# A change to a kernel

A Trainium2 kernel in raw Bass. Each change is traced through the code before it is run; then its result is given, and at the end why.

## The inputs

From the reference program:

~~~python
D_MODEL = 1024
BATCH = 1
SEQ = 512
DEPTH = 2
GRID_W = 64
CTX_LEN = 256
N_MIXERS = 3
DN_ALPHA = (2 * DEPTH) ** 0.25
DN_BETA = (8 * DEPTH) ** -0.25
LN_EPS = 1e-5
RK_HEAD = 64
RK_HEADS = D_MODEL // RK_HEAD
RK_DECAY_LORA = 64
RK_ICLR_LORA = 64
RK_GATE_LORA = 128
RK_DECAY_SCALE = math.exp(-0.5)
RK_GN_EPS = 64e-5
POOL_WINDOWS = (2, 4, 8, 16)
POOL_GROUP = D_MODEL // len(POOL_WINDOWS)
GDN_HEAD = 128
GDN_HEADS = D_MODEL // GDN_HEAD
GDN_CONV = 4
GDN_CHUNK = 64
GDN_NORM_EPS = 1e-6
GDN_IN = 4 * D_MODEL + 4 * GDN_HEADS
D_FF = 2816
N_EXPERTS = 8
TOP_K = 2
D_FF_EXPERT = 1408
N_RWKV_LAYERS = len(range(0, DEPTH, N_MIXERS))
N_POOL_LAYERS = len(range(1, DEPTH, N_MIXERS))
N_GDN_LAYERS = len(range(2, DEPTH, N_MIXERS))
N_DENSE_LAYERS = len(range(0, DEPTH, 2))
N_MOE_LAYERS = len(range(1, DEPTH, 2))
DEPTH_2 = 1
HEAD_DIM = 64
MIX_WIDTH = D_MODEL
WIDTH_A = MIX_WIDTH // 2
WIDTH_B = MIX_WIDTH - WIDTH_A
N_HEADS_A = WIDTH_A // HEAD_DIM
CONV_WIDTH = 3
def setup_inputs(seed=0):
    out = dict(first_inputs(seed))
    for name, value in second_inputs(seed + 1).items():
        if name != "x":
            out[name + "_2"] = value
    return out
def setup_inputs(seed=0):
    import zlib
    import numpy as np
    out = dict(_drawn_inputs(seed))
    spreads = {}
    factors = {'ctx': 5.675,
     'c_ctx': 5.844,
     'rk_w1': 3.408,
     'rk_w2': 3.507,
     'rk_k_k': 6.218,
     'rk_lnx_g': 3.09,
     'rk_lnx_b': 8.0,
     'moe_router_b': 5.662,
     'norm1_g_2': 3.198,
     'q_norm_a_2': 8.0,
     'k_norm_a_2': 8.0,
     'q_norm_b_2': 8.0,
     'k_norm_b_2': 8.0,
     'lambda_q1_2': 3.799,
     'lambda_k1_2': 3.555,
     'lambda_q2_2': 4.277,
     'lambda_k2_2': 3.64,
     'conv_b_2': 5.056}
    for name, (base, spread) in spreads.items():
        noise = np.random.default_rng([zlib.crc32(name.encode()), seed]).standard_normal(out[name].shape)
        drawn = base * np.exp(spread * noise) if base else spread * noise
        out[name] = jnp.asarray(drawn.astype(out[name].dtype))
    for name, factor in factors.items():
        out[name] = (out[name] * factor).astype(out[name].dtype)
    return out
~~~

## The kernel

This version passes the check below. Parts that the changes do not touch are left out, as marked.

~~~python
from contextlib import ExitStack
import numpy as np
from concourse import mybir
from concourse.bass import AP, IndirectOffsetOnAxis, ds
F32 = mybir.dt.float32
I32 = mybir.dt.int32
F32R = mybir.dt.float32r
ALU = mybir.AluOpType
ACT = mybir.ActivationFunctionType
AX = mybir.AxisListType.X
P = 128
D = 1024
KT = D // P
SEQ = 512
CTX = 256
TOK = CTX + SEQ
# ... lines 17 to 33 left out
GRID_W = 64
CH = 64
NCH = TOK // CH
CCH = CTX // CH
SLOTS = 3
SLOT = FT * P
# ... lines 40 to 59 left out
    def __init__(self, sem, names, first=0):
        self.sem, self.names, self.next, self.first = sem, list(names), 0, first
        assert len(set(self.names)) == len(self.names)
    def at(self, name, it=0):
        return it * len(self.names) + self.names.index(name) + (1 + self.first)
# ... lines 65 to 68 left out
    def did(self, name):
        assert self.names[self.next % len(self.names)] == name, (name, self.names[self.next % len(self.names)])
        self.next += 1
        return self.sem, 1
class Ring:
    def __init__(self, nc, ctx):
        with nc.sbuf_tensor("w_ring_parts", [P, SLOTS * SLOT], F32R) as self.parts:
            pass
        self.all = ctx.enter_context(nc.sbuf_tensor("w_ring", [P, SLOTS * SLOT], F32))
# ... lines 78 to 82 left out
        self.split = [ctx.enter_context(nc.semaphore(f"w_split{s}")) for s in range(SLOTS)]
# ... lines 84 to 97 left out
        self.nc, self.ring, self.width = nc, ring, width
# ... lines 99 to 109 left out
        ring = self.ring
# ... lines 111 to 134 left out
        self.nc, self.ring, self.name, self.UP = kernel.nc, kernel.ring, name, up
# ... lines 136 to 146 left out
        n, at, width = self.where(item)
        before = item - 2
# ... lines 149 to 157 left out
        n, at, width = self.where(item)
# ... lines 159 to 161 left out
    def up(self, pe, ps, n, hi, lo, entered=None):
        ring, s, w_hi, w_lo = self.ring, n % SLOTS, self.hi[n % 2], self.lo[n % 2]
# ... lines 164 to 176 left out
        ring, n = self.ring, self.UP + c
# ... lines 178 to 200 left out
    def __init__(self, kernel, ctx, name, src, own, gamma, beta, layer, scale, shift, SQ, R, H, HH=None, HL=None):
        self.k, self.nc, self.src, self.own, self.SQ, self.R, self.H, self.HH, self.HL = kernel, kernel.nc, src, own, SQ, R, H, HH, HL
# ... lines 203 to 220 left out
        ps, src, SQ, mean = self.k.ps, self.src, self.SQ, self.k.con("mean")
# ... lines 222 to 238 left out
        S, dve_m, act_m = self.nc.scalar, self.dve_m, self.act_m
# ... lines 240 to 249 left out
        S, dve_m, act_m = self.nc.scalar, self.dve_m, self.act_m
# ... lines 251 to 263 left out
        V, SQ, R, src, own, dve_m, act_m, ps = (self.nc.vector, self.SQ, self.R, self.src, self.own, self.dve_m, self.act_m, self.k.ps)
# ... lines 265 to 286 left out
        dve.wait_ge(act_m.sem, act_m.at("root"))
# ... lines 288 to 290 left out
        V, R, src, own, dve_m, act_m = self.nc.vector, self.R, self.src, self.own, self.dve_m, self.act_m
# ... lines 292 to 308 left out
        self.k, self.nc, self.src, self.gamma, self.beta, self.SQ, self.R = kernel, kernel.nc, src, gamma, beta, SQ, R
# ... lines 310 to 320 left out
        ps, src, SQ, mean = self.k.ps, self.src, self.SQ, self.k.con("mean")
# ... lines 322 to 334 left out
        S, src, dve_m, act_m = self.nc.scalar, self.src, self.dve_m, self.act_m
# ... lines 336 to 346 left out
        V, src, SQ, R, ps, dve_m, act_m = self.nc.vector, self.src, self.SQ, self.R, self.k.ps, self.dve_m, self.act_m
# ... lines 348 to 355 left out
        dve.wait_ge(act_m.sem, act_m.at("root"))
# ... lines 357 to 382 left out
def project(pe, ring, ps, n, m_tiles, k_tiles, moving, width=BANK, between=None):
# ... lines 384 to 393 left out
class Kernel:
# ... lines 395 to 398 left out
    def sb(self, ctx, name, *shape):
        return ctx.enter_context(self.nc.sbuf_tensor("sb_" + name, [P, *shape], F32))
    def right(self, ctx, name):
        return ctx.enter_context(self.nc.sbuf_tensor("sb_" + name, [P, KT, SEQ], F32, side="right"))
    def before(self, name, *shape):
        with self.nc.sbuf_tensor(f"sb_{name}", [P, *shape], F32) as early:
            pass
        return early
    def shared(self, ctx, name, *shape):
        with self.nc.sbuf_tensor(f"sb_{name}", [P, *shape], F32) as whole:
            pass
        return whole, ctx.enter_context(self.nc.sbuf_tensor(f"sb_{name}_rest", [P, *shape], F32R))
    def marks(self, name, names, first=0):
        return Marks(self.sem(name), names, first)
    def sem(self, name):
        sem = self.nc.alloc_semaphore(name=name)
# ... lines 415 to 423 left out
    def con(self, name, i=0, n=P):
        a = CONST[name][0] + i
        return self.cst[:, a:a + n] if a < KEPT else self.masks[:, a - KEPT:a - KEPT + n]
# ... lines 427 to 439 left out
            self.ps = ctx.enter_context(nc.psum_tensor("ps", [P, 8, BANK], F32))
# ... lines 441 to 475 left out
    def opening(self, h, xx, xk, xv, xr, TW, TA, TG, s_wr, KV1, s_kst, XKL, XVL, XVH):
        nc, A, ring, ps, mod = self.nc, self.A, self.ring, self.ps, self.mod
        S, V, G = nc.scalar, nc.vector, nc.gpsimd
# ... lines 479 to 489 left out
        s_sum, s_k, s_v = self.sem("ada_summed"), self.sem("k_copied"), self.sem("v_copied")
# ... lines 491 to 498 left out
        with ExitStack() as st:
# ... lines 500 to 504 left out
            first = [ring.buf[s][:, 0:2048] for s in range(3)]
# ... lines 506 to 513 left out
            with nc.Block() as block:
# ... lines 515 to 664 left out
                def _(pool):
# ... lines 666 to 676 left out
                    for k in range(4, KT):
                        to, back = (CTX + GRID_W, CTX) if k < 6 else (CTX, CTX + GRID_W)
# ... lines 679 to 686 left out
                def _(dve):
# ... lines 688 to 703 left out
                    for k in range(4):
                        to, back = (slice(1, GRID_W), slice(0, GRID_W - 1)) if k < 2 else (slice(0, GRID_W - 1), slice(1, GRID_W))
# ... lines 706 to 746 left out
                    for c in range(KT):
# ... lines 748 to 756 left out
                        V.tensor_copy(KV[b][:, 1, :].rearrange("p (a n) -> p a n", a=2),
                                      ps[:, 4 * b + 2:4 * b + 4, 0:HALF]).then_inc(s_v, 1)
# ... lines 759 to 778 left out
    def pairs(self, TW, TA, TG, YG, xr, s_wr, s_kst):
        nc, A, ring, ps = self.nc, self.A, self.ring, self.ps
        V, S, G = nc.vector, nc.scalar, nc.gpsimd
        N, QUADS = KT, NCH // 4
        NG, LAST, H6, MASKS = N * QUADS, 4, TOK // 2, 12
        FRONT = ("score", "trans", "first", "X", "T", "turn")
# ... lines 785 to 789 left out
        def chunk_at(n, d):
            if d == 0:
                return n * CH
            return (CCH - 1 - n) * CH if n < CCH else (NCH - 1 - (n - CCH)) * CH
# ... lines 794 to 800 stand in the diff
        def front(g):
            p, q = divmod(g, QUADS)
            return p, [4 * q + i for i in range(4)]
        def quad(g):
            p, cur = front(g) if g < NG else (None, [])
            pp, prev = front(g - 1) if g else (None, [])
            out = []
            for i in range(4):
# ... lines 809 to 815 stand in the diff
                links += [[(pp, f"{x}{n}")] for x in "WU"] * (n % 4 > 0)
                links += [[(pp, f"Y{n}")] * lat(n) + [(pp, f"Z{n}")] * (n < NCH - 1)]
            turns = []
            for lev in range(LAST + 1):
                for head in "XT":
                    for n in cur:
                        out.append((p, f"{head}{lev}.{n}"))
                        if turns and (head == "X" or n % 4):
# ... lines 824 to 829 left out
        plan, turn = [], 0
        for x in main:
            if x in ("Gkq", "Pw1", "Pa0", "Pa1", "Pnorm", "Pg"):
                for n in range(turn, turn + 1 + (x in ("Pnorm", "Pg"))):
                    plan.append(("receptance", 0, n))
                turn = n + 1
            plan.append(("feature", 0, x))
        for p in range(N):
# ... lines 838 to 848 left out
            first, turn, stop = 4, len(quad(QUADS * p)), len(rec) - 12
            done = [0, 0]
            for i, x in enumerate(rec):
                for at, (side, lo, hi) in enumerate(((early, first, turn), (after, turn, stop))):
                    due = len(side) * min(max(i - lo, 0), hi - lo) // (hi - lo)
                    plan += side[done[at]:due]
                    done[at] = due
                plan.append(("rec", *x))
        plan += [("rec", *x) for x in quad(NG)] + [("output", N - 1, x) for x in outs]
        fronts = [x for kind, p, x in plan if kind == "rec" and p == 0 and x.rstrip("0123456789.") in FRONT]
        links = [x for kind, p, x in plan if kind == "rec" and p == 0 and x not in fronts]
        def following(names, table):
            return [y + x[len(x.rstrip("0123456789.")):] for x in names for y in table.get(x.rstrip("0123456789."), ())]
        pe_f = self.marks("front_pe", [x for x in fronts if x.rstrip("0123456789.") in ("score", "trans", "X", "T")])
# ... lines 863 to 869 stand in the diff
        f_pe, f_act, f_dve, f_pool = (self.marks("feat_" + e, [x[1:] for x in feats if x[0] == c])
                                      for e, c in (("pe", "P"), ("act", "A"), ("dve", "D"), ("pool", "G")))
        o_pe, o_act, o_dve, o_pool = (self.marks("out_" + e, [x[1:] for x in outs if x[0] == c])
                                      for e, c in (("pe", "P"), ("act", "A"), ("dve", "D"), ("pool", "G")))
        s_scan, s_mask, s_omka, s_diag = self.sem("scan_in"), self.sem("masks_in"), self.sem("one_minus_ka"), self.sem("masks_with_diagonal")
        s_kw, s_v, s_r2 = ([self.sem(f"{q}_in{u}") for u in range(2)] for q in ("k_w", "v", "r"))
        s_r, s_re, s_rst = self.sem("r_summed"), self.sem("r_copied"), [self.sem(f"r_stored{i}") for i in range(4)]
        with ExitStack() as st:
# ... lines 878 to 880 left out
            V2, BON, GT = self.sb(st, "v", 2, TOK), self.sb(st, "bon", 2, SEQ), self.sb(st, "g", 2, SEQ)
            SG, PI = (self.sb(st, n, 2, 2, TOK) for n in ("sg", "Pi"))
            EXFR = self.sb(st, "ex_and_FR", 6 * TOK + 4 * SEQ)
            EX = EXFR[:, 0:6 * TOK].rearrange("p (u d t) -> p u d t", u=3, d=2)
            FR2 = EXFR[:, 6 * TOK:6 * TOK + 4 * SEQ].rearrange("p (u d t) -> p u d t", u=2, d=2)
            PE2, OMKA = self.sb(st, "pend", 2, 2, NCH), self.sb(st, "omka", N)
            Y, YS, W2 = self.sb(st, "Y", 2, SEQ), self.sb(st, "ysum", 2, SEQ), self.sb(st, "w_pair", 2, 5 * P)
            Zb, Us = self.sb(st, "Z", 2, 2, CH), self.sb(st, "Us", 2, CH)
            mC, mL, mT = self.sb(st, "mask_score", 2, 4, CH), self.sb(st, "mask_level", 6, 2, CH), self.sb(st, "mask_turned", 2, CH)
            RB = self.sb(st, "r_rows", 4, SEQ)
# ... lines 891 to 897 stand in the diff
                return self.par[:, pair0 + 9 * p + i:pair0 + 9 * p + i + 1]
            def split(x):
                head = x.rstrip("0123456789.")
                rest = x[len(head):].split(".")
                return head, int(rest[-1]), int(rest[0])
            def place(p, n):
# ... lines 904 to 909 stand in the diff
                    def block(name, hh, n):
                        return A["consts"][hh, CONST[name][0]:CONST[name][1]].rearrange("p (a n) -> p a n", n=P)[:, 0:n, hh]
                    def loads(p):
# ... lines 913 to 916 left out
                        sp.dma_start(V2[:, u, :], kv[:, TOK:2 * TOK]).then_inc(s_v[u], 16)
# ... lines 918 to 930 left out
                    r_load(1)
                    for p in range(2, N):
# ... lines 933 to 939 stand in the diff
                    self.first_weights(sp, A["w_o"], 2 * KT * P)
                @block.gpsimd
                def _(pool):
                    def feature(x, p):
                        u = p % 2
                        k, r, ex, sg, Pi, v = k2[:, u, :], r2[:, u, :], EX[:, p % 3], SG[:, u], PI[:, u], V2[:, u, :]
                        def act(name):
                            pool.wait_ge(f_act.sem, f_act.at(name, p))
# ... lines 948 to 954 left out
                        if x == "ex0":
                            pool.wait_ge(f_dve.sem, f_dve.at("scan0.2", p))
                            if p >= 3:
                                pool.wait_ge(pe_c.sem, pe_c.at(f"W{NCH - 1}", p - 3))
# ... lines 959 to 985 left out
                        if x == "R":
                            act("P1")
                            act("rk")
                            if p >= 2:
                                pool.wait_ge(pe_c.sem, pe_c.at(f"Y{NCH - 1}", p - 2))
                            return G.tensor_tensor(FR2[:, u], cs[:, :, CTX:TOK], r.unsqueeze(1).broadcast_to([P, 2, SEQ]), ALU.mult)
                        if x == "kds":
                            pool.wait_ge(f_pe.sem, f_pe.at("norm", p))
# ... lines 994 to 997 left out
                    def output(x, p):
                        u = p % 2
                        def act(name):
                            pool.wait_ge(o_act.sem, o_act.at(name, p))
                        if x == "y":
                            pool.wait_ge(act_c.sem, act_c.at(f"Y{NCH - 1}", p))
# ... lines 1004 to 1015 left out
                    for kind, p, x in plan:
# ... lines 1017 to 1026 left out
                        head, n, lev = split(x)
                        s, i = place(p, n)
                        u = p % 2
                        if head == "score":
                            if p == 0 and n == 0:
                                pool.wait_ge(s_diag, 2)
                            pool.wait_ge(dve_f.sem, dve_f.at(f"LK{n}", p))
                            M = LK[:, s, i, :, 0, :]
# ... lines 1035 to 1040 left out
                def _(pe):
                    def feature(x, p):
                        u = p % 2
                        W = W2[:, u, :]
                        def act(name, q=p):
                            pe.wait_ge(f_act.sem, f_act.at(name, q))
                        def both(lhsT, src):
                            for b in range(2):
                                last = pe.matmul(ps[:, 6 + b, 0:H6], lhsT, src[:, b * H6:(b + 1) * H6], start=True, stop=True)
                            return last
# ... lines 1051 to 1057 stand in the diff
                            act("w0")
                            return both(W[:, P:2 * P], TW)
                        if x == "a0":
# ... lines 1061 to 1065 left out
                        if x == "norm":
                            act("a1")
                            act("sq")
                            return both(self.con("hsum"), t1)
                        if x == "g":
                            act("root")
# ... lines 1072 to 1087 stand in the diff
                        pe.wait_ge(o_act.sem, o_act.at("sq", p))
                        if p + 1 < N:
                            pe.wait_ge(f_dve.sem, f_dve.at("bonus", p + 1))
                        return pe.matmul(ps[:, 7, :], self.con("hmean"), YS[:, 0, :], start=True, stop=True)
                    for kind, p, x in plan:
                        if kind == "receptance":
                            w = ring.all[:, 2 * KT * P * (x // 2):2 * KT * P * (x // 2 + 1)]
# ... lines 1095 to 1103 left out
                        if kind == "feature":
                            if x[0] == "P":
                                feature(x[1:], p).then_inc(*f_pe.did(x[1:]))
                            continue
                        if kind == "output":
                            if x[0] == "P":
                                output(x[1:], p).then_inc(*o_pe.did(x[1:]))
                                if p == N - 1 and x == "Pvar":
                                    self.keep_warm(pe, 3, 7)
                            continue
                        head, n, lev = split(x)
                        if head in ("first", "turn"):
# ... lines 1116 to 1123 stand in the diff
                        if head == "score":
                            if n == 0:
                                pe.wait_ge(s_re, KT)
# ... lines 1127 to 1131 left out
                            if n >= 4:
                                pe.wait_ge(act_f.sem, act_f.at(f"t{LAST}.{n - 4}", p))
                            elif p:
                                pe.wait_ge(act_f.sem, act_f.at(f"t{LAST}.{n + 8}", p - 1))
                            for d in range(2):
                                for o, w in ((0, FB), (2, FK)):
                                    for hh in heads:
                                        to = 256 * d + o * CH
                                        src, out = FA[hh, d, at(d)], ps[hh, i, to:to + CH]
                                        if lat(n):
                                            r = FR[hh, d, chunk_at(n, d) - CTX:chunk_at(n, d) - CTX + CH]
                                            src = AP(src.tensor, src.offset, [src.ap[0], (r.offset - src.offset, 2), (1, CH)])
# ... lines 1144 to 1164 stand in the diff
                            else:
                                pe.wait_ge(dve_f.sem, dve_f.at(f"first{n}", p))
                            for d in range(2):
                                for hh in heads:
                                    last = pe.matmul(ps[hh, i, d * CH:(d + 1) * CH], M[hh, d, 0, :], tb[hh, d, 0, :],
                                                     start=True, stop=True)
                        elif head == "T":
                            pe.wait_ge(dve_f.sem, dve_f.at(f"x{lev}.{n}", p))
                            if lev:
                                pe.wait_ge(dve_f.sem, dve_f.at(f"turn{lev - 1}.{n}", p))
                            else:
                                pe.wait_ge(pool_f.sem, pool_f.at(f"firstT{n}", p))
                            for d in range(2):
                                to = 256 + d * CH
                                for hh in heads:
                                    w, src = (tb[hh, d, 1, :], x2[hh, d, :]) if lev < LAST else (x2[hh, d, :], tb[hh, d, 1, :])
                                    last = pe.matmul(ps[hh, i, to:to + CH], w, src, start=True, stop=True)
# ... lines 1182 to 1191 stand in the diff
                                                         start=False, stop=True)
                        elif head == "U":
                            pe.wait_ge(act_c.sem, act_c.at(f"W{n}", p))
                            for d in range(2):
                                to = 2 * P + d * CH
                                for hh in heads:
                                    last = pe.matmul(ps[hh, 5, to:to + CH], tb[hh, d, 1, :], Ws[hh, d, :], start=True, stop=True)
                        elif head == "Z":
                            pe.wait_ge(act_c.sem, act_c.at(f"U{n}", p))
# ... lines 1201 to 1218 stand in the diff
                                to = d * CH
                                c = chunk_at(n, d) - CTX
# ... lines 1221 to 1227 stand in the diff
                @block.scalar
                def _(act):
                    def feature(x, p):
                        u = p % 2
                        def pe(name):
                            act.wait_ge(f_pe.sem, f_pe.at(name, p))
                        if x in ("w0", "w1", "a0", "a1"):
# ... lines 1235 to 1241 stand in the diff
                            return S.activation(halves(dst), ps[:, 6:8, 0:H6], ACT.Sigmoid, bias=par("wa".index(x[0]) * 2 + d, p))
                        if x == "sq":
                            act.wait_ge(f_pool.sem, f_pool.at("kq", p))
                            if p:
                                act.wait_ge(f_pe.sem, f_pe.at("coef", p - 1))
                            return S.activation(t1[:, :], kq[:, :], ACT.Square)
                        if x == "root":
# ... lines 1249 to 1257 left out
                        if x == "rk":
                            act.wait_ge(s_r2[u], 16 * (p // 2 + 1))
                            act.wait_ge(f_dve.sem, f_dve.at("kkn", p))
                            return S.activation(kq[:, 0:SEQ], r2[:, u, :], ACT.Copy, scale=par(6, p))
                        if x == "g":
# ... lines 1263 to 1265 left out
                            return S.activation(GT[:, u], ps[:, 6, :], ACT.Copy)
                        if x == "Pe":
                            act.wait_ge(f_act.sem, f_act.at("P1", p))
                            if p >= 2:
# ... lines 1270 to 1275 stand in the diff
                            return S.activation(EX[:, p % 3, d, :], EX[:, p % 3, d, :], ACT.Exp, scale=-DECAY)
                        if x.startswith("Pi"):
                            return S.activation(PI[:, u, d, :], cs[:, d, :], ACT.Exp, scale=DECAY)
                        act.wait_ge(f_act.sem, f_act.at(f"Pi{d}", p))
# ... lines 1280 to 1289 left out
                    for kind, p, x in plan:
                        if kind == "receptance":
# ... lines 1292 to 1294 left out
                            S.activation(RB[:, x % 4, :], ps[:, x % 6, :], ACT.Copy).then_inc(s_re, 1)
# ... lines 1296 to 1298 left out
                        if kind == "feature":
                            if x[0] == "A":
                                feature(x[1:], p).then_inc(*f_act.did(x[1:]))
                            continue
                        if kind == "output":
                            if x[0] == "A":
                                output(x[1:], p).then_inc(*o_act.did(x[1:]))
                            continue
                        head, n, lev = split(x)
# ... lines 1308 to 1315 stand in the diff
                                         ACT.Copy).then_inc(*act_f.did("t" + x[1:]))
                        elif head == "W":
                            act.wait_ge(pe_c.sem, pe_c.at(x, p))
                            S.activation(Ws[:, :, :].rearrange("p d n -> p (d n)"), ps[:, 5, 0:P],
                                         ACT.Copy).then_inc(*act_c.did(x))
                        elif head == "U":
                            act.wait_ge(pe_c.sem, pe_c.at(x, p))
                            S.activation(Us[:, :, :].rearrange("p d n -> p (d n)"), ps[:, 5, 256:384], ACT.Copy,
                                         scale=-1.0).then_inc(*act_c.did(x))
                        elif head == "Y":
                            act.wait_ge(pe_c.sem, pe_c.at(x, p))
                            if n == CCH and p:
                                act.wait_ge(o_pool.sem, o_pool.at("y", p - 1))
                            to, step = chunk_at(n, 0) - CTX, SEQ + chunk_at(n, 1) - chunk_at(n, 0)
                            y = Y[:, 0, to:to + CH]
                            dst = AP(y.tensor, y.offset, [y.ap[0], (step, 2), (1, CH)])
                            S.activation(dst, ps[:, 4, 0:P].rearrange("p (d n) -> p d n", d=2),
                                         ACT.Copy).then_inc(*act_c.did(x))
                @block.vector
                def _(dve):
                    def feature(x, p):
                        u = p % 2
                        if x.startswith("scan"):
                            d, c = int(x[4]), int(x[6])
                            lo, hi = SC_CUTS[c]
                            if c == 0:
                                if p == 0:
                                    dve.wait_ge(s_scan, 16)
                                dve.wait_ge(f_act.sem, f_act.at(f"w{d}", p))
                                if p:
                                    dve.wait_ge(f_pool.sem, f_pool.at("R", p - 1))
                                    dve.wait_ge(f_act.sem, f_act.at("Pe", p - 1))
                            return V.tensor_tensor_scan(cs[:, d, lo:hi], scan[:, lo:hi], SG[:, u, d, lo:hi], 0.0,
                                                        ALU.mult, ALU.add)
                        if x.startswith("rec"):
                            lo, hi = REC_CUTS[int(x[3])]
                            dve.wait_ge(f_act.sem, f_act.at("root", p))
# ... lines 1353 to 1356 left out
                        dve.wait_ge(f_pe.sem, f_pe.at("coef", p))
                        dve.wait_ge(s_v[u], 16 * (p // 2 + 1))
# ... lines 1359 to 1361 left out
                    def output(x, p):
# ... lines 1363 to 1366 left out
                        dve.wait_ge(o_act.sem, o_act.at("root", p))
# ... lines 1368 to 1370 left out
                    for kind, p, x in plan:
# ... lines 1372 to 1381 left out
                        head, n, lev = split(x)
# ... lines 1383 to 1392 left out
                        if head == "score":
                            dve.wait_ge(pe_f.sem, pe_f.at(x, p))
# ... lines 1395 to 1400 stand in the diff
                        elif head == "turn":
                            dve.wait_ge(act_f.sem, act_f.at(f"t{lev}.{n}", p))
                            V.transpose(TB[:, s, i, :, 1, :], TB[:, s, i, :, 0, :]).then_inc(*dve_f.did(x))
                        elif head == "X":
                            dve.wait_ge(pe_f.sem, pe_f.at(x, p))
                            V.tensor_tensor(Xs[:, i], ps[:, i, 0:P].rearrange("p (d n) -> p d n", d=2), mL[:, lev + 1, :, :],
                                            ALU.mult).then_inc(*dve_f.did("x" + x[1:]))
                        elif head == "Z":
                            dve.wait_ge(pe_c.sem, pe_c.at(x, p))
# ... lines 1410 to 1415 left out
        ring = self.ring
# ... lines 1417 to 1419 left out
    def residual(self, name, src, n, m_tiles, k_tiles, moving, layer, gate, alpha, load_x=None, parts=False):
        with ExitStack() as st:
            split = None
            if parts:
                split = Split(self.nc, st, self.ring, name, m_tiles * k_tiles * P)
                split.whole = [moving(k) for k in range(k_tiles)]
                split.x_hi, split.x_lo = (st.enter_context(self.nc.sbuf_tensor(f"sb_{name}_{q}", [P, k_tiles, SEQ], F32R))
# ... lines 1427 to 1433 left out
    def residual_block(self, name, src, n, m_tiles, k_tiles, moving, layer, gate, alpha, load_x, split):
        nc, ring, ps, X = self.nc, self.ring, self.ps, self.X
        T = X if alpha is None else self.T
        V = nc.vector
# ... lines 1438 to 1440 left out
        with nc.Block() as block:
            @block.sync
            def _(sp):
                if load_x is not None:
                    sp.dma_start(X[:, :, :], load_x).then_inc(s_x, 16)
# ... lines 1446 to 1462 left out
            def _(act):
                if split:
                    for k in range(k_tiles):
                        nc.scalar.activation(split.x_hi[:, k, :], split.whole[k], ACT.Copy).then_inc(self.s_hi, 1)
# ... lines 1467 to 1518 left out
    def ffn(self):
        nc, A, ring, ps, H, X, mod = self.nc, self.A, self.ring, self.ps, self.H, self.X, self.mod
        S, V = nc.scalar, nc.vector
# ... lines 1522 to 1669 left out
    def pool(self):
        nc, ring, ps, X, T = self.nc, self.ring, self.ps, self.X, self.T
        V, S = nc.vector, nc.scalar
# ... lines 1673 to 1775 left out
    def experts(self):
        nc, A, ring, ps, H = self.nc, self.A, self.ring, self.ps, self.H
# ... lines 1778 to 1786 left out
        V, S = nc.vector, nc.scalar
# ... lines 1788 to 1808 left out
        with ExitStack() as st:
# ... lines 1810 to 1815 left out
            with nc.sbuf_tensor("sb_moe_w_first", [P, SLOT], F32):
# ... lines 1817 to 1824 left out
            rank, E, Z, mx, first, second, sel, row, tmp, tmp2, tmp3, tmp4, jump = (
# ... lines 1826 to 1840 left out
            with nc.Block() as block:
# ... lines 1842 to 1981 left out
                def _(act):
# ... lines 1983 to 2006 left out
                    with act.Fori(0, n) as i:
                        def turned(b):
                            act.wait_ge(pe_m.sem, pe_m.at(f"t{b}", i))
                            w = min(4, ET - 4 * b)
                            S.activation(HH[:, 4 * b:4 * b + w, :], ps[:, HTB[b], 0:w * P].rearrange(
                                "p (k n) -> p k n", n=P), ACT.Copy).then_inc(*act_m.did(f"t{b}"))
# ... lines 2013 to 2032 left out
                def _(dve):
# ... lines 2034 to 2072 left out
                    V.tensor_scalar(first[:, :, :], rank[:, :, :], 0.5, None, ALU.is_lt).then_inc(*did("first"))
# ... lines 2074 to 2152 left out
                    with dve.Fori(0, n) as i:
                        def turned(b):
                            dve.wait_ge(act_m.sem, act_m.at(f"t{b}", i))
                            w = min(4, ET - 4 * b)
                            V.tensor_tensor(HL[:, 4 * b:4 * b + w, :], ps[:, HTB[b], 0:w * P].rearrange("p (k n) -> p k n", n=P),
                                            HH[:, 4 * b:4 * b + w, :].bitcast(F32), ALU.subtract).then_inc(*dve_m.did(f"t{b}"))
# ... lines 2159 to 2198 left out
    def collect(self):
        nc, A, ps, T, X = self.nc, self.A, self.ps, self.T, self.X
        V, S = nc.vector, nc.scalar
# ... lines 2202 to 2244 left out
    def attention(self):
        nc, A, ring, ps, X, T, H, mod = self.nc, self.A, self.ring, self.ps, self.X, self.T, self.H, self.mod
        V, S = nc.vector, nc.scalar
        with ExitStack() as st:
            NORM = self.before("qkv_squares", KT + 1, SEQ)
            QK = self.sb(st, "qk", 16, SEQ)
            VV = self.sb(st, "vv", 2, TT, BANK)
# ... lines 2252 to 2254 left out
            O = self.B0
# ... lines 2256 to 2258 left out
        for i, head in ((2, t + 8), (0, 2 * t), (1, 2 * t + 1)):
            sp.dma_start(dst[:, i, :], self.toeplitz(head, width)).then_inc(sem, 16)
    def qkv(self, QK, VV, lam, NORM, s_g):
        nc, A, ring, ps, H = self.nc, self.A, self.ring, self.ps, self.H
        V, S = nc.vector, nc.scalar
# ... lines 2264 to 2271 left out
        with nc.sbuf_tensor("sb_qkv_hh", [P, KT, SEQ], F32R, side="right") as HH:
            with nc.sbuf_tensor("sb_qkv_hl", [P, KT, SEQ], F32R, side="right") as HL:
# ... lines 2274 to 2431 left out
    def heads(self, QK, VV, lam, O, s_g):
        nc, ps = self.nc, self.ps
        V, S, G = nc.vector, nc.scalar, nc.gpsimd
# ... lines 2435 to 2460 left out
        with ExitStack() as st:
# ... lines 2462 to 2470 left out
            heads = (slice(0, 64), slice(64, P))
# ... lines 2472 to 2642 left out
    def convffn(self):
        nc, A, ring, ps, X, H, mod = self.nc, self.A, self.ring, self.ps, self.X, self.H, self.mod
        V, S = nc.vector, nc.scalar
# ... lines 2646 to 2793 left out
def _layout(z):
# ... lines 2795 to 2828 left out
    def side(x, y):
# ... lines 2830 to 2850 left out
    head = 2 * np.arange(16)[:, None] + np.arange(P)[None] // CH
# ... lines 2852 to 2893 left out
~~~

## The check

Each version is built for the chip and then run in the instruction-level simulator with its race detector on. The run must end, and the outputs must be finite and agree with the reference within bounds. A version can fail by a data race, a semaphore race, a deadlock, NaN or inf, wrong values, a read of memory that it has not written, or a refusal by the build. The simulator fills memory that was never written with NaN and refuses most reads of bytes that still belong to an earlier tile.

## Change 1, to the kernel above

~~~diff
--- before.py
+++ after.py
@@ -794,7 +794,7 @@
         main = ["Gkq", "Pw0", "Aw0", "Pw1", "Aw1", "Dscan0.0", "Pa0", "Aa0", "Dscan0.1", "Pa1", "Aa1", "Dscan0.2", "Gex0",
                 "Asq", "Dscan1.0", "Pnorm", "Dscan1.1", "Aroot", "Dscan1.2", "Gex1", "Drec0", "Gin1", "Drec1", "Drec2",
                 "Drec3", "Drec4", "Drec5", "Dkkn", "APx0", "APi0", "APx1", "APi1", "AP0", "Gkka", "AP1", "APe", "GA", "Pg",
-                "Ag", "GB", "Akd0", "Akd1", "Ark", "Gkdk", "GK", "GR", "Gkds", "Gcoefin"]
+                "Ag", "Pv", "Av", "GB", "Akd0", "Akd1", "Ark", "Gkdk", "GK", "GR", "Gkds", "Gcoefin"]
         late = ["Pcoef", "Dbonus"]
         outs = ["Gy", "Pmean", "Dyc", "Asq", "Pvar", "Aroot", "Drec0", "Drec1", "Drec2", "Drec3", "Gyn", "Aaff", "Gbonus",
                 "Gated"]
@@ -809,7 +809,7 @@
                 out += [(p, f"score{n}") for n in cur[i:i + 1]]
                 if i % 2:
                     out += [(pp, f"{'WU'[i // 2]}{n}") for n in prev[0:1]]
-                out += [(p, f"trans{n}") for n in cur[i:i + 1]]
+                out += [(p, f"trans{n}") for n in cur[i:i + 1 - i % 2]]
             out += [(p, f"first{n}") for n in cur]
             links = []
             for n in prev:
@@ -863,7 +863,7 @@
         pe_c = self.marks("chain_pe", links)
         act_f = self.marks("front_act", following(fronts, {"trans": ["tr"], "T": ["t"]}))
         act_c = self.marks("chain_act", following(links, {"W": ["W"], "U": ["U"], "Y": ["Y"]}))
-        dve_f = self.marks("front_dve", following(fronts, {"score": ["LK"], "first": ["first"], "X": ["x"], "turn": ["turn"]}))
+        dve_f = self.marks("front_dve", following(fronts, {"score": ["LK"], "trans": ["tr"], "first": ["first"], "X": ["x"], "turn": ["turn"]}))
         dve_c = self.marks("chain_dve", [f"z{x[1:]}" for x in links if x[0] == "Z"])
         pool_f = self.marks("front_pool", following(fronts, {"score": ["I", "firstT"]}))
         feats = main + late
@@ -891,7 +891,8 @@
             id2, scan = self.sb(st, "id_twice", CH), self.sb(st, "scan_steps", TOK)
             TB, Ws, Xs = self.sb(st, "tb", 2, 4, 2, 2, CH), self.sb(st, "ws", 2, CH), self.sb(st, "xs", 4, 2, CH)
             LK = ring.all[:, 0:8 * 512].rearrange("p (s i d o n) -> p s i d o n", s=2, i=4, d=2, o=4)
-            TR = ring.all[:, 8 * 512:16 * 512].rearrange("p (s i d o n) -> p s i d o n", s=2, i=4, d=2, o=4)
+            TR = ring.all[:, 8 * 512:12 * 512].rearrange("p (s i d o n) -> p s i d o n", s=2, i=4, d=2, o=2)
+            VT = ring.all[:, 12 * 512:12 * 512 + 2 * TOK].rearrange("p (u c n) -> p u c n", u=2, c=NCH)
             heads = (slice(0, CH), slice(CH, P))
             pair0 = COLS["pair"][0]
             def par(i, p):
@@ -904,6 +905,8 @@
                 return (QUADS * p + n // 4) % 2, n % 4
             def halves(x):
                 return x.rearrange("p (a b) -> p a b", a=2)
+            def turned(tokens, h):
+                return ps[tokens, 4, :].rearrange("p (o h n) -> p o h n", o=4, h=2)[:, :, h, :]
             with nc.Block() as block:
                 @block.sync
                 def _(sp):
@@ -933,7 +936,7 @@
                         sp.wait_ge(f_pool.sem, f_pool.at("coefin", p - 2))
                         sp.wait_ge(f_pe.sem, f_pe.at("g", p - 2))
                         sp.wait_ge(f_dve.sem, f_dve.at("bonus", p - 2))
-                        sp.wait_ge(pe_f.sem, pe_f.at(f"trans{NCH - 1}", p - 2))
+                        sp.wait_ge(f_pe.sem, f_pe.at("v", p - 2))
                         loads(p)
                         r_load(p)
                     sp.wait_ge(pe_c.sem, pe_c.at(f"Y{NCH - 1}", N - 1))
@@ -1051,7 +1054,7 @@
                         if x == "w0":
                             pe.wait_ge(s_kw[u], 32 * (p // 2 + 1))
                             if p:
-                                act("g", p - 1)
+                                act("v", p - 1)
                                 pe.wait_ge(f_dve.sem, f_dve.at("bonus", p - 1))
                             return both(W[:, 0:P], TW)
                         if x == "w1":
@@ -1072,16 +1075,25 @@
                             if p >= 2:
                                 pe.wait_ge(o_dve.sem, o_dve.at("yc", p - 2))
                             return pe.matmul(ps[:, 6, :], W[:, 4 * P:5 * P], TG[:, :], start=True, stop=True)
+                        if x == "v":
+                            pe.wait_ge(s_v[u], 16 * (p // 2 + 1))
+                            act("g")
+                            if p >= 2:
+                                pe.wait_ge(o_act.sem, o_act.at("root", p - 2))
+                            for c in range(NCH // 2):
+                                last = pe.transpose(ps[:, 6 + c // 3, c % 3 * P:(c % 3 + 1) * P], V2[:, u, c * P:(c + 1) * P],
+                                                    self.con("id"))
+                            return last
                         if p >= 2:
                             pe.wait_ge(o_act.sem, o_act.at("root", p - 2))
-                        act("root")
+                        act("v")
                         pe.wait_ge(f_pool.sem, f_pool.at("coefin", p))
                         return pe.matmul(ps[:, 7, :], self.con("hsum"), t1[:, 0:SEQ], start=True, stop=True)
                     def output(x, p):
                         if x == "mean":
                             pe.wait_ge(o_pool.sem, o_pool.at("y", p))
                             if p + 2 < N + 1 and p + 1 < N:
-                                pe.wait_ge(f_act.sem, f_act.at("g", p + 1))
+                                pe.wait_ge(f_act.sem, f_act.at("v", p + 1))
                                 if p + 2 < N:
                                     pe.wait_ge(f_act.sem, f_act.at("root", p + 2))
                             return pe.matmul(ps[:, 6, :], self.con("hmean"), YS[:, 0, :], start=True, stop=True)
@@ -1116,8 +1128,8 @@
                             continue
                         s, i = place(p, n)
                         u = p % 2
-                        M, tr, tb, x2 = LK[:, s, i], TR[:, s, i], TB[:, s, i], Xs[:, i]
-                        FA, FB, FK, FR, v = EX[:, p % 3], SG[:, u], PI[:, u], FR2[:, u], V2[:, u, :]
+                        M, tr, tb, x2 = LK[:, s, i], [TR[:, s, i ^ d, d] for d in range(2)], TB[:, s, i], Xs[:, i]
+                        FA, FB, FK, FR = EX[:, p % 3], SG[:, u], PI[:, u], FR2[:, u]
                         ident = self.con("id")
                         def at(d):
                             return slice(chunk_at(n, d), chunk_at(n, d) + CH)
@@ -1144,21 +1156,21 @@
                                             out = ps[hh, i, to:to + P].rearrange("p (o n) -> p o n", o=2)
                                         last = pe.matmul(out, w[hh, d, at(d)], src, start=True, stop=True)
                         elif head == "trans":
-                            if n == 0:
-                                pe.wait_ge(s_v[u], 16 * (p // 2 + 1))
                             if n:
-                                pe.wait_ge(act_f.sem, act_f.at(f"tr{n - 1}", p))
+                                pe.wait_ge(act_f.sem, act_f.at(f"tr{n - 2}", p))
+                                pe.wait_ge(dve_f.sem, dve_f.at(f"tr{n - 2}", p))
                             elif p:
-                                pe.wait_ge(act_f.sem, act_f.at(f"tr{NCH - 1}", p - 1))
+                                pe.wait_ge(act_f.sem, act_f.at(f"tr{NCH - 2}", p - 1))
+                                pe.wait_ge(dve_f.sem, dve_f.at(f"tr{NCH - 2}", p - 1))
                             if n == 0 and p:
                                 pe.wait_ge(act_c.sem, act_c.at(f"Y{7}", p - 1))
                             if n == 4 and p:
                                 pe.wait_ge(act_c.sem, act_c.at(f"Y{NCH - 1}", p - 1))
                             for d in range(2):
-                                for o, src in ((1, FK[:, d, at(d)]), (2, v[:, at(d)]), (3, FB[:, d, at(d)])):
-                                    for hh in heads:
-                                        to = 256 * d + o * CH
-                                        last = pe.matmul(ps[hh, 4, to:to + CH], src[hh], ident[hh, hh], start=True, stop=True)
+                                first = min(chunk_at(n, d), chunk_at(n + 1, d))
+                                for o, w in enumerate((FK, FB)):
+                                    to = (2 * d + o) * P
+                                    last = pe.transpose(ps[:, 4, to:to + P], w[:, d, first:first + P], ident)
                         elif head == "X":
                             if lev:
                                 pe.wait_ge(act_f.sem, act_f.at(f"t{lev - 1}.{n}", p))
@@ -1182,10 +1194,12 @@
                         elif head == "W":
                             if n:
                                 pe.wait_ge(dve_c.sem, dve_c.at(f"z{n - 1}", p))
+                            else:
+                                pe.wait_ge(f_act.sem, f_act.at("v", p))
                             for d in range(2):
                                 to = d * CH
                                 for hh in heads:
-                                    last = pe.matmul(ps[hh, 5, to:to + CH], M[hh, d, 2, :], tr[hh, d, 2, :], start=True, stop=(n == 0))
+                                    last = pe.matmul(ps[hh, 5, to:to + CH], M[hh, d, 2, :], VT[hh, u, chunk_at(n, d) // CH, :], start=True, stop=(n == 0))
                                 if n:
                                     for hh in heads:
                                         last = pe.matmul(ps[hh, 5, to:to + CH], FA[hh, d, at(d)], Zb[hh, n % 2, d, :],
@@ -1201,18 +1215,14 @@
                             for d in range(2):
                                 to = 3 * P + d * CH
                                 for hh in heads:
-                                    pe.matmul(ps[hh, 5, to:to + CH], tr[hh, d, 1, :], tr[hh, d, 2, :], start=True, stop=False)
+                                    pe.matmul(ps[hh, 5, to:to + CH], tr[d][hh, 0, :], VT[hh, u, chunk_at(n, d) // CH, :], start=True, stop=False)
                                 if n:
                                     for hh in heads:
                                         pe.matmul(ps[hh, 5, to:to + CH], ident[hh, hh], Zb[hh, n % 2, d, :], start=False, stop=False)
                                 for hh in heads:
-                                    last = pe.matmul(ps[hh, 5, to:to + CH], tr[hh, d, 3, :], Us[hh, d, :], start=False, stop=True)
+                                    last = pe.matmul(ps[hh, 5, to:to + CH], tr[d][hh, 1, :], Us[hh, d, :], start=False, stop=True)
                         elif head == "Y":
                             pe.wait_ge(act_c.sem, act_c.at(f"U{n}", p))
-                            if n < 8:
-                                pe.wait_ge(act_f.sem, act_f.at(f"tr{(n | 3) + 4}", p))
-                            elif p + 1 < N:
-                                pe.wait_ge(act_f.sem, act_f.at(f"tr{(n | 3) - 8}", p + 1))
                             if n > CCH:
                                 pe.wait_ge(act_c.sem, act_c.at(f"Y{n - 1}", p))
                             for d in range(2):
@@ -1221,7 +1231,7 @@
                                 for hh in heads:
                                     pe.matmul(ps[hh, 4, to:to + CH], Zb[hh, n % 2, d, :], FR[hh, d, c:c + CH], start=True, stop=False)
                                 for hh in heads:
-                                    pe.matmul(ps[hh, 4, to:to + CH], tr[hh, d, 2, :], M[hh, d, 3, :], start=False, stop=False)
+                                    pe.matmul(ps[hh, 4, to:to + CH], VT[hh, u, chunk_at(n, d) // CH, :], M[hh, d, 3, :], start=False, stop=False)
                                 for hh in heads:
                                     last = pe.matmul(ps[hh, 4, to:to + CH], Us[hh, d, :], M[hh, d, 1, :], start=False, stop=True)
                         last.then_inc(*(pe_f if head in FRONT else pe_c).did(x))
@@ -1235,7 +1245,7 @@
                             pe(x)
                             d = int(x[1])
                             if x == "w0" and p >= 2:
-                                act.wait_ge(pe_f.sem, pe_f.at(f"trans{NCH - 1}", p - 2))
+                                act.wait_ge(pe_f.sem, pe_f.at(f"score{NCH - 1}", p - 2))
                             if x == "a0" and p:
                                 act.wait_ge(f_pool.sem, f_pool.at("kds", p - 1))
                             dst = SG[:, u, d, :] if x[0] == "w" else a[:, d, :]
@@ -1270,6 +1280,17 @@
                                 act.wait_ge(dve_c.sem, dve_c.at(f"z{NCH - 2}", p - 2))
                             S.activation(PE2[:, u, 0, :], cs[:, 0, :].rearrange("p (c t) -> p c t", t=CH)[:, :, CH - 1], ACT.Copy)
                             return S.activation(PE2[:, u, 1, :], cs[:, 1, :].rearrange("p (c t) -> p c t", t=CH)[:, :, 0], ACT.Copy)
+                        if x == "v":
+                            pe("v")
+                            if p >= 2:
+                                act.wait_ge(pe_c.sem, pe_c.at(f"Y{NCH - 1}", p - 2))
+                            for parity, tokens in enumerate(heads):
+                                for side, hh in enumerate(heads):
+                                    last = S.activation(
+                                        VT[hh, u, :, :].rearrange("p (g c q) n -> p g c q n", g=2, c=3, q=2)[:, :, :, parity, :],
+                                        ps[tokens, 6:8, 0:3 * P].rearrange("p g (c h n) -> p g c h n", c=3, h=2)[:, :, :, side, :],
+                                        ACT.Copy)
+                            return last
                         d = int(x[-1])
                         act.wait_ge(f_pool.sem, f_pool.at(("ex0", "in1")[d], p))
                         if x.startswith("Px"):
@@ -1308,8 +1329,9 @@
                         s, i = place(p, n)
                         if head == "trans":
                             act.wait_ge(pe_f.sem, pe_f.at(x, p))
-                            S.activation(TR[:, s, i, :, 1:4, :], ps[:, 4, :].rearrange("p (d o n) -> p d o n", d=2, o=4)[:, :, 1:4, :],
-                                         ACT.Copy).then_inc(*act_f.did(f"tr{n}"))
+                            for b, hh in enumerate(heads):
+                                last = S.activation(TR[hh, s, i + b].rearrange("p d o n -> p (d o) n"), turned(hh, b), ACT.Copy)
+                            last.then_inc(*act_f.did(f"tr{n}"))
                         elif head == "T":
                             act.wait_ge(pe_f.sem, pe_f.at(x, p))
                             S.activation(TB[:, s, i, :, int(lev == LAST), :], ps[:, i, 256:384].rearrange("p (d n) -> p d n", d=2),
@@ -1395,6 +1417,11 @@
                             by = 1 if lat(n) else 2
                             V.tensor_tensor(LK[:, s, i, :, ::by, :], ps[:, i, :].rearrange("p (d o n) -> p d o n", d=2, o=4)[:, :, ::by, :],
                                             mC[:, :, ::by, :], ALU.mult).then_inc(*dve_f.did(f"LK{n}"))
+                        elif head == "trans":
+                            dve.wait_ge(pe_f.sem, pe_f.at(x, p))
+                            for b, tokens in enumerate(heads):
+                                last = V.tensor_copy(TR[heads[1 - b], s, i + b].rearrange("p d o n -> p (d o) n"), turned(tokens, 1 - b))
+                            last.then_inc(*dve_f.did(f"tr{n}"))
                         elif head == "first":
                             dve.wait_ge(pool_f.sem, pool_f.at(f"firstT{n}", p))
                             V.transpose(TB[:, s, i, :, 0, :], TB[:, s, i, :, 1, :]).then_inc(*dve_f.did(x))
~~~

### Trace

1. The hunks in order.
   - `main` gains `Pv`, `Av`.
   - `trans` is emitted for `cur[i:i + 1 - i % 2]`.
   - `dve_f` gains `tr` marks.
   - `TR` shrinks to o=2, and `VT` is carved from the ring.
   - `turned` views bank 4.
   - SP's V2 reload waits on `f_pe` `v`.
   - PE `w0`, `coef` and `mean` wait on ACT `v`, and PE `v` transposes V2 into banks 6 and 7.
   - `tr` becomes a list over d, and `trans` uses paired transposes.
   - W, Z and Y read `VT`; W0 waits on `v`; Y loses its `tr` waits.
   - ACT `w0` waits on `score11`; ACT `v` fills `VT`.
   - The `trans` copy is split between ACT and DVE.

2. Names. For i=0 and 2 the slice holds one chunk; for i=1 and 3 it is empty (`cur[1:1]`, `cur[3:3]`). The marks are therefore trans and tr 0, 2, 4, 6, 8, 10. PE waits on `tr{n - 2}` for n=2..10 and on `tr{NCH - 2}` = tr10 for n=0, p>0. All exist in both `act_f` and `dve_f`. `trans{NCH-1}` no longer exists, and both of its printed uses were replaced. Hidden lines could still name an odd mark, and no printed line decides that.

3. Space. `TR` has 2·4·2·2·64 = 2048 columns, 4096:6144. `VT` has 2·768 = 1536, ending at 7680, below the old end of 8192. Receptance weights also occupy 0:8192: does `VT` overwrite those of x=6 and 7? They are emitted at `Pg`, ahead of `Pv`. PE finishes matmuls in program order, and `Av` begins with `pe("v")`, so the weights have been consumed.

4. `VT` contents. Transpose c writes bank 6+c//3, columns (c%3)·128: c=0 goes to bank 6 column 0, c=3 to bank 7 column 0, c=5 to bank 7 column 256. Partition t holds token 128c+t, and the columns are (h, n). ACT moves token half `parity` and head `side` to partitions `hh`, chunk 2c+parity. Both views are [64, 2, 3, 64]. Starts at 0 and 64 are quadrant starts, the output is SBUF, and four copies fill all 12 chunks on 128 partitions. `VT[hh, u, chunk_at(n, d) // CH, :]` is then the old `tr[hh, d, 2, :]`.

5. `TR` contents. For n=0, d=0: first=0, half 0 is chunk 0 and half 1 is chunk 1. For d=1, positions are 192 and 128, first=128, so half 1 is n=0 and half 0 is n=1. For n=4, d=1: positions 704 and 640, first=640, the same swap. For n=10: 320 and 256, the same. ACT writes head b of half b at i+b; DVE writes head 1-b of half b at i+b. All four (half, head) cells are filled, with i+b at most 3. `TR[:, s, i ^ d, d]` selects half i%2 for d=0 and the other half for d=1. Index 0 is FK and 1 is FB, matching the former 1 and 3. No cell is left unwritten or swapped.

6. Y lost its waits. May Y write bank 4, 0:128 while a copy still reads it? The front order is score0, trans0, score1, W of the previous quad, score2, trans2, score3, U of the previous quad. ACT's U follows the later `tr` copy on a strict FIFO queue, and Y waits on `U{n}`. For DVE, `out.append((p, f"{head}{lev}.{n}"))` places X0 before any linked turn. X0 waits on `first{n}`, a later count of the same `dve_f` than both `tr` marks, so it cannot be reached without them. In `quad(NG)` there is no new trans. Odd trans3, which used to follow U, is gone, so this removal has cover.

7. TR lifetime. Z of quad g runs within quad g+1, after X waits there have passed quad g's `tr`. For the last quad, X of that quad already waited on `first`, counted after tr10. The same TR half is rewritten at g+2, where ACT and DVE wait on a `pe_f` trans issued after those Z matmuls. Bank 4 is rewritten only after both copies; the Y7 and Y11 waits at n=0 and n=4 remain.

8. Banks 6 and 7. `v` waits on ACT `g`, which follows `root` on ACT; `w0` already waited on `bonus` of p-1. For p≥2, `g` waited on `yc` of p-2 and `v` waits on output `root` of p-2. Readers afterwards are closed: `coef` waits `act("v")`, `mean` of p waits on `v` of p+1, and the next `w0` waits on `v` of p-1.

9. V2, SG and VT reuse. SP waits on PE `v` of p-2 and still on `bonus`. ACT `w0` waits on `score11`, which follows trans10 on PE and in `pe_f`, so SG and PI reads are done. VT[u] is rewritten after Y11 of p-2, its last reader; W0 waits on `v` before its first read.

10. Deadlock. `Av` of p waits on Y11 of p-2, and `Pv` on output `root` of p-2. Either would hang if the plan placed it ahead of a step on its own queue that its producer waits for. `APe` precedes `Av` and already waits on z10 of p-2; `Pg` already waits on `yc` of p-2. The lines dividing `early`, `after` and `outs` are left out, so this remains a risk and no cycle is shown.

11. ACT and DVE `trans` copies both wait only on `pe_f.at(x, p)` and then read bank 4, partitions 0:64 followed by 64:128, at disjoint columns. Does anything order them? Nothing does. The Trainium skill's page on PSUM says two engines in one bank and quadrant collide on the chip even when both only read. The check names a PSUM bank conflict under data races; whether that covers a read against a read, with no write to make the values depend on order, is not shown. Both reads return settled data in an ordering sense, and both complete before any write to that bank (step 6). This is the serious exposure.

12. Legality. `pe.transpose` takes fp32 128×128 with a full identity into one bank; `V.tensor_copy` has one PSUM input. `first` assigned inside the PE body is local and shadows nothing printed there.

13. Weighing. Values, slots, counters and reuse all close. The riskiest new access is the unordered pair of bank-4 reads; the write side is closed by `first{n}` ahead of Y and by the doubled `tr` waits. The forecast is a narrow pass, with a bank conflict from those reads as the main alternative and the plan order of `Pv` behind it.

Verdict before the run: it passes the check (chance of passing: 57 in 100).

### Result

The version failed with a data race.

~~~text
PsumBankConflict: PSUM bank conflict (core 0): Activation READ(ps) and the earlier DVE READ(ps) both use PSUM bank 4, partitions 0-31, and nothing orders them: the earlier instruction is DVE instruction #185 and engine Activation is only synchronized with DVE instructions through #180.
Prior Instruction I-14724 : DVE TensorCopy wait:S[front_pe]>=2 out=[dt.float32@w_ring_set+544768:[[8448, 64], [1, 256]]] in=[dt.float32@ps_set+2112:[[4096, 64], [128, 4], [1, 64]]] 
Current Instruction I-12659 : ACT Activation wait:S[front_pe]>=2 out=[dt.float32@w_ring_set+4096:[[8448, 64], [1, 256]]] in=[dt.float32@ps_set+2048:[[4096, 64], [128, 4], [1, 64]], 0, 1, 0] func=ActivationFunctionType.Copy 
~~~

## Trying a fix

Step 11 found this. Both instructions wait only for front_pe at 2, which is trans0. The Activation copy reads partitions 0:64 of bank 4 while DVE #185 may still read them; Activation is synchronized with DVE only through #180. One repair is to order the two copies.

~~~diff
--- before.py
+++ after.py
@@ -1420,4 +1420,5 @@
                         elif head == "trans":
                             dve.wait_ge(pe_f.sem, pe_f.at(x, p))
+                            dve.wait_ge(act_f.sem, act_f.at(f"tr{n}", p))
                             for b, tokens in enumerate(heads):
                                 last = V.tensor_copy(TR[heads[1 - b], s, i + b].rearrange("p d o n -> p (d o) n"), turned(tokens, 1 - b))
~~~

The mark tr{n} of act_f comes with the second ACT copy, so both DVE copies follow both ACT copies. The next trans on PE already waits for both engines. No mark is added, and the ACT copy needs only PE's trans, so no cycle is visible. A later fault in the Pv and Av placement, or in left-out readers of banks 6 and 7, could have been hidden, but a pass is likelier. Chance of passing: 80 in 100.

The patched version passed the check.

The run confirms that ordering the DVE copies after ACT's `tr{n}` removes the conflict, and that `Pv` and `Av` as placed end in the simulator; the patched version was not run on a chip. The patch cures the fault and keeps the split. It gives up all overlap of the two engines' copies of one `trans`, also between partitions 0:64 and 64:128, where the quadrants differ.

## Why change 1 failed

The deciding rule is in the message and in the Trainium skill's page on PSUM: two engines may not access one bank and quadrant together, reads against reads included. Disjoint columns do not help. Before the change ACT alone made the `trans` copy, so no second engine read these transposes.

A chip would be harmed where the copies overlap: that page measured ScalarE-read with VectorE-read raising `PSUM_COLLISION`, with colliding readers mostly getting wrong data. This kernel on a chip was not run.

The trace in hindsight. Step 11 found the pair, the shared wait and the missing order, cited the right rule, then left open whether it decides: whether the check covers "a read against a read, with no write to make the values depend on order, is not shown". Its sentence "The check names a PSUM bank conflict under data races" is also unsupported: the check as printed names a data race and says nothing of PSUM banks. The page's rule, which includes two reads, was the one to weigh, and the run showed that the check applies it and reports the conflict as a data race. Step 13 then called these reads only "the riskiest new access" and forecast a pass, although nothing in the printed code orders them.

Step 10's open plan order did not turn into a fault: the patched version keeps the same `Pv` and `Av`, and passed.

To carry over. When a change lets two of TensorE, ScalarE and VectorE access one PSUM bank and quadrant, two reads included, check that semaphores order the two accesses, directly or through a chain; a common wait on the PE producer does not, and disjoint columns do not excuse it.
